# FFN elementwise stage: which SBUF tile carries the gated activation from the gate step to the multiply by the up projection

A Trainium2 kernel in raw Bass, reviewed for correctness before it was run.

## The reference

~~~python
import jax
import jax.numpy as jnp
from jax import lax
import numpy as np
D_MODEL = 1024
BATCH = 1
SEQ = 512
DEPTH = 1
CHUNK = 64
Q_BLOCK = 128
EPS = 1e-6
H_M = 4
W_M = D_MODEL // 2
DH_M = W_M // H_M
CONV_K = 4
H_F = 8
W_F = D_MODEL // 2
DH_F = W_F // H_F
D_FF = (8 * D_MODEL + 3 * 256 - 1) // (3 * 256) * 256
IN_SIZES = (W_M, W_M, W_M, W_M, H_M, H_M, W_F, W_F, W_F, H_F, D_MODEL, D_MODEL)
N_IN = sum(IN_SIZES)
MF_OFF = 4 * W_M + H_M
FF_OFF = 4 * W_M + 2 * H_M + 3 * W_F
kernel_name = "hybrid_mlstm_fox_block"
def rmsnorm(x, g):
    xf = x.astype(jnp.float32)
    y = xf * lax.rsqrt(jnp.mean(xf * xf, axis=-1, keepdims=True) + EPS)
    return (y * g.astype(jnp.float32)).astype(x.dtype)
def split_heads(t, n_heads):
    b, s, _ = t.shape
    return t.reshape(b, s, n_heads, -1).transpose(0, 2, 1, 3)
def merge_heads(t):
    b, h, s, d = t.shape
    return t.transpose(0, 2, 1, 3).reshape(b, s, h * d)
def causal_depthwise_conv(u, w, b):
    y = lax.conv_general_dilated(
        u, w[:, None, :].astype(u.dtype), window_strides=(1,),
        padding=[(CONV_K - 1, 0)], dimension_numbers=("NWC", "WIO", "NWC"),
        feature_group_count=u.shape[-1])
    return y + b.astype(u.dtype)
def mlstm_chunkwise(q, k, v, log_i, log_f):
    bsz, nh, s, d = q.shape
    nc = s // CHUNK
    def to_chunks(t):
        t = t.reshape(bsz, nh, nc, CHUNK, *t.shape[3:])
        return jnp.moveaxis(t, 2, 0)
    causal = jnp.tril(jnp.ones((CHUNK, CHUNK), dtype=bool))
    def step(carry, inp):
        c_mat, n_vec, m_prev = carry
        qc, kc, vc, ic, fc = inp
        b = jnp.cumsum(fc, axis=-1)
        log_d = jnp.where(causal, b[..., :, None] - b[..., None, :] + ic[..., None, :], -jnp.inf)
        m_inter = b + m_prev[..., None]
        m_t = jnp.maximum(m_inter, jnp.max(log_d, axis=-1))
        a = jnp.exp(m_inter - m_t)
        s_qk = jnp.einsum("bhtd,bhsd->bhts", qc, kc) * jnp.exp(log_d - m_t[..., None])
        num = a[..., None] * jnp.einsum("bhtk,bhkv->bhtv", qc, c_mat) + jnp.einsum("bhts,bhsv->bhtv", s_qk, vc)
        den = a * jnp.einsum("bhtk,bhk->bht", qc, n_vec) + jnp.sum(s_qk, axis=-1)
        h = num / jnp.maximum(jnp.abs(den), jnp.exp(-m_t))[..., None]
        b_last = b[..., -1]
        log_w = b_last[..., None] - b + ic
        m_new = jnp.maximum(b_last + m_prev, jnp.max(log_w, axis=-1))
        decay = jnp.exp(b_last + m_prev - m_new)
        w = jnp.exp(log_w - m_new[..., None])
        c_new = decay[..., None, None] * c_mat + jnp.einsum("bhs,bhsk,bhsv->bhkv", w, kc, vc)
        n_new = decay[..., None] * n_vec + jnp.einsum("bhs,bhsk->bhk", w, kc)
        return (c_new, n_new, m_new), h
    init = (jnp.zeros((bsz, nh, d, d), jnp.float32),
            jnp.zeros((bsz, nh, d), jnp.float32),
            jnp.zeros((bsz, nh), jnp.float32))
    _, hs = lax.scan(step, init, (to_chunks(q), to_chunks(k), to_chunks(v),
                                  to_chunks(log_i), to_chunks(log_f)))
    return jnp.moveaxis(hs, 0, 2).reshape(bsz, nh, s, d)
def forgetting_attention(q, k, v, log_f):
    s = q.shape[2]
    scale = q.shape[-1] ** -0.5
    cum = jnp.cumsum(log_f, axis=-1)
    outs = []
    for blk in range(s // Q_BLOCK):
        lo = blk * Q_BLOCK
        hi = lo + Q_BLOCK
        logits = (jnp.einsum("bhtd,bhsd->bhts", q[:, :, lo:hi], k[:, :, :hi]) * scale
                  + (cum[:, :, lo:hi, None] - cum[:, :, None, :hi]))
        mask = (lo + jnp.arange(Q_BLOCK))[:, None] >= jnp.arange(hi)[None, :]
        p = jax.nn.softmax(jnp.where(mask, logits, -jnp.inf), axis=-1)
        outs.append(jnp.einsum("bhts,bhsd->bhtd", p, v[:, :, :hi]))
    return jnp.concatenate(outs, axis=2)
def swiglu(h, w_gate, w_up, w_down):
    return (jax.nn.silu(h @ w_gate) * (h @ w_up)) @ w_down
def setup_inputs(seed: int = 0) -> dict:
    key = jax.random.key(seed)
    ks = jax.random.split(key, 16)
    def dense(k, shape, fan_in):
        return jax.random.normal(k, shape, jnp.float32) * fan_in ** -0.5
    def gain(k, shape):
        return 1.0 + 0.02 * jax.random.normal(k, shape, jnp.float32)
    x = jax.random.normal(ks[0], (BATCH, SEQ, D_MODEL), jnp.float32)
    norm1_g = gain(ks[1], (DEPTH, D_MODEL))
    w_in = dense(ks[2], (DEPTH, D_MODEL, N_IN), D_MODEL)
    b_in = 0.02 * jax.random.normal(ks[3], (DEPTH, N_IN), jnp.float32)
    b_in = b_in.at[:, MF_OFF:MF_OFF + H_M].add(jnp.linspace(3.0, 6.0, H_M))
    b_in = b_in.at[:, FF_OFF:FF_OFF + H_F].add(jnp.linspace(2.0, 6.0, H_F))
    conv_w = dense(ks[4], (DEPTH, CONV_K, 2 * W_M), CONV_K)
    conv_b = 0.02 * jax.random.normal(ks[5], (DEPTH, 2 * W_M), jnp.float32)
    mlstm_norm_g = gain(ks[6], (DEPTH, W_M))
    w_br_mlstm = dense(ks[7], (DEPTH, W_M, D_MODEL), W_M)
    w_br_fox = dense(ks[8], (DEPTH, W_F, D_MODEL), W_F)
    w_out = dense(ks[9], (DEPTH, D_MODEL, D_MODEL), D_MODEL)
    norm2_g = gain(ks[10], (DEPTH, D_MODEL))
    w_gate = dense(ks[11], (DEPTH, D_MODEL, D_FF), D_MODEL)
    w_up = dense(ks[12], (DEPTH, D_MODEL, D_FF), D_MODEL)
    w_down = dense(ks[13], (DEPTH, D_FF, D_MODEL), D_FF)
    norm_f_g = gain(ks[14], (D_MODEL,))
    return {"x": x, "norm1_g": norm1_g, "w_in": w_in, "b_in": b_in,
            "conv_w": conv_w, "conv_b": conv_b, "mlstm_norm_g": mlstm_norm_g,
            "w_br_mlstm": w_br_mlstm, "w_br_fox": w_br_fox, "w_out": w_out,
            "norm2_g": norm2_g, "w_gate": w_gate, "w_up": w_up, "w_down": w_down,
            "norm_f_g": norm_f_g}
def reference(x, norm1_g, w_in, b_in, conv_w, conv_b, mlstm_norm_g, w_br_mlstm,
              w_br_fox, w_out, norm2_g, w_gate, w_up, w_down, norm_f_g):
    f32 = jnp.float32
    split_points = np.cumsum(IN_SIZES)[:-1].tolist()
    for l in range(DEPTH):
        h = rmsnorm(x, norm1_g[l])
        z = h @ w_in[l] + b_in[l]
        mq, mk, mv, mo, mi, mf, fq, fk, fv, ff, gm, gf = jnp.split(z, split_points, axis=-1)
        qk = jax.nn.silu(causal_depthwise_conv(jnp.concatenate([mq, mk], axis=-1), conv_w[l], conv_b[l]))
        mq, mk = qk[..., :W_M], qk[..., W_M:]
        hm = mlstm_chunkwise(
            split_heads(mq, H_M).astype(f32),
            split_heads(mk, H_M).astype(f32) * DH_M ** -0.5,
            split_heads(mv, H_M).astype(f32),
            mi.astype(f32).transpose(0, 2, 1),
            jax.nn.log_sigmoid(mf.astype(f32)).transpose(0, 2, 1))
        hm = hm * lax.rsqrt(jnp.mean(hm * hm, axis=-1, keepdims=True) + EPS)
        y_m = (merge_heads(hm) * mlstm_norm_g[l].astype(f32)
               * jax.nn.sigmoid(mo.astype(f32))).astype(x.dtype)
        hf = forgetting_attention(
            split_heads(fq, H_F).astype(f32),
            split_heads(fk, H_F).astype(f32),
            split_heads(fv, H_F).astype(f32),
            jax.nn.log_sigmoid(ff.astype(f32)).transpose(0, 2, 1))
        y_f = merge_heads(hf).astype(x.dtype)
        mix = jax.nn.sigmoid(gm) * (y_m @ w_br_mlstm[l]) + jax.nn.sigmoid(gf) * (y_f @ w_br_fox[l])
        x = x + mix @ w_out[l]
        x = x + swiglu(rmsnorm(x, norm2_g[l]), w_gate[l], w_up[l], w_down[l])
    return rmsnorm(x, norm_f_g)
_drawn_inputs = setup_inputs
def setup_inputs(seed=0):
    import zlib
    import numpy as np
    out = dict(_drawn_inputs(seed))
    spreads = {}
    factors = {'norm1_g': 4.34,
     'conv_b': 52.859,
     'mlstm_norm_g': 8.0,
     'norm2_g': 4.102,
     'norm_f_g': 8.235}
    for name, (base, spread) in spreads.items():
        noise = np.random.default_rng([zlib.crc32(name.encode()), seed]).standard_normal(out[name].shape)
        drawn = base * np.exp(spread * noise) if base else spread * noise
        out[name] = jnp.asarray(drawn.astype(out[name].dtype))
    for name, factor in factors.items():
        out[name] = (out[name] * factor).astype(out[name].dtype)
    return out
~~~

## The kernel before

This version read memory that it had not written, or went out of bounds:

~~~text
RuntimeError: Attempt to read data for sbuf tensor y_pair_129 (id: 86) accessed memory that's potentially conflicting with
  - work2_70 (line 135, 
~~~

Parts that the change does not touch are left out, as marked.

~~~python
import numpy as np
import concourse.bass as bass
from concourse import mybir
from contextlib import ExitStack
F32 = mybir.dt.float32
F32R = mybir.dt.float32r
BF16 = mybir.dt.bfloat16
ACT = mybir.ActivationFunctionType
ALU = mybir.AluOpType
AX = mybir.AxisListType
P = 128
D = 1024
SEQ = 512
ROWS = SEQ // P
KD = D // P
HALF = D // 2
H_M, H_F = 4, 8
W_M = W_F = D // 2
DH_M, DH_F = W_M // H_M, W_F // H_F
KB = W_M // P
CONV_K = 4
D_FF = 2816
F_BLOCKS = D_FF // P
EPS = 1e-6
LANES = H_M + H_F
NEG = -1.0e30
C_QK = 0
C_MV = 2 * W_M
C_MO = 3 * W_M
C_MI = 4 * W_M
C_FQK = C_MI + 2 * H_M
C_FV = C_FQK + 2 * W_F
C_FF = C_FV + W_F
C_GM = C_FF + H_F
C_GF = C_GM + D
V_QK, V_MO, V_FQK, V_GM, V_GF = 0, 8, 12, 20, 28
V_CONVW, V_CONVB, V_NORM, N_VEC = 36, 68, 76, 80
RING = 4
STAGES = 2
AHEAD = 2
GRAN = 1024
def block_kernel(nc, x, norm1_g, w_in, b_in, conv_w, conv_b, mlstm_norm_g, w_br_mlstm,
# ... lines 43 to 77 left out
    G_GATE = len(granules)
# ... lines 79 to 82 left out
    G_MV = len(granules)
    for i in range(2):
        row_slot(w_in, 4 * i, C_MV)
    G_FV = len(granules)
    for i in range(2):
        row_slot(w_in, 4 * i, C_FV)
    G_FQK = len(granules)
    for i in range(4):
        column_slot(w_in, C_FQK + 2 * P * i)
    G_MO = len(granules)
    for i in range(2):
        column_slot(w_in, C_MO + 2 * P * i)
    G_BR = len(granules)
# ... lines 96 to 102 left out
    G_OUT = len(granules)
    S_OUT = len(slots)
# ... lines 105 to 107 left out
    G_FFN = len(granules)
# ... lines 109 to 120 left out
    G_DOWN = len(granules)
    D_GRAN = F_BLOCKS // 2
# ... lines 123 to 129 left out
    N_GRAN = len(granules)
    ctx = ExitStack()
    with ctx:
# ... lines 133 to 135 left out
        K = 1024
        A = 0
# ... lines 138 to 141 left out
        B = A + 16896
        hT_hi = at("hT_hi", [P, KD, SEQ], F32R, B)
        hT_lo = at("hT_lo", [P, KD, SEQ], F32R, B + 16 * K)
        C = B + 32 * K
# ... lines 146 to 149 left out
        G = C + 8 * K * RING
# ... lines 151 to 153 left out
        W = G + 8 * K
# ... lines 155 to 157 left out
        R = W + 12 * K
# ... lines 159 to 174 left out
        N_E = sum(SEQ - P * j for j in range(ROWS))
# ... lines 176 to 188 left out
        xn2 = [at(f"xn2{i}", [P, D], F32, R + 40 * K + 4 * K * i) for i in range(2)]
        aT = at("aT", [P, F_BLOCKS, SEQ], F32, R)
        aT_lo = at("aT_lo", [P, F_BLOCKS, SEQ], F32R, R)
        aT_hi = at("aT_hi", [P, F_BLOCKS, SEQ], F32R, R + 44 * K)
# ... lines 193 to 196 left out
        quarters = at("quarters", [P, 4, SEQ // 2], F32, W + 8 * K)
        y_pair = at("y_pair", [P, 2, SEQ], F32, W + 4 * K)
        s_sum = [at(f"s_sum{i}", [P, KD, P], F32, R + 76 * K + 4 * K * i) for i in range(2)]
        S = R + 88 * K
# ... lines 201 to 235 left out
        psum = [ctx.enter_context(nc.psum_tensor(f"bank{i}", [P, 512], F32)) for i in range(8)]
        def sem(name):
            return ctx.enter_context(nc.semaphore(name))
# ... lines 239 to 439 left out
        def _(act):
# ... lines 441 to 657 left out
            def take_aT_hi(f):
                act.wait_ge(ffn_step, 4 * (f // 2) + 3 + f % 2)
                act.activation(aT_hi[:, f, :], aT[:, f, :], ACT.Copy).then_inc(aT_hi_ready, 1)
            for p in range(F_BLOCKS // 2):
                g = ffn_first[p]
# ... lines 663 to 706 left out
        def _(dve):
# ... lines 708 to 880 left out
                if h >= 2:
                    dve.wait_ge(ymT_lo_ready, h - 1)
                dve.tensor_tensor(work[4 + h % 2][:, :], psum[head_T_bank(h)][:, :], o_gate[:, h, :], ALU.mult).then_inc(y_m32, 1)
            def take_ymT_lo(h):
                dve.wait_ge(ymT_hi_ready, h + 1)
                dve.tensor_tensor(ymT_lo[:, h, :], work[4 + h % 2][:, :], ymT_hi[:, h, :].bitcast(F32),
                                  ALU.subtract).then_inc(ymT_lo_ready, 1)
            QK_SCALE = 0.25 * DH_M ** -0.5
            def mask_stabiliser(h):
                dve.wait_ge(m_spread, h + 1)
                if h >= 2:
                    dve.wait_ge(decay_exp, 10 * (h - 1))
                dve.tensor_tensor(stab_masked[h % 2][:, :].rearrange("p (q t) -> p q t", q=ROWS),
                                  psum[2][:, :].rearrange("p (q t) -> p q t", q=ROWS),
                                  mask_T[:, :].rearrange("p (a t) -> p a t", a=1).to_broadcast([P, ROWS, P]),
                                  ALU.add).then_inc(m_masked, 1)
            def head_mean_square(h):
                dve.wait_ge(h_squared, h + 1)
                if h >= 1:
                    dve.wait_ge(h_rstd, h)
                dve.reduce_sum(head_ms[:, :], work[2][:, :].rearrange("p (q d) -> p q d", q=ROWS), AX.X).then_inc(h_mean, 1)
                dve.wait_ge(h_mean, 2 * h + 1)
                dve.tensor_scalar(head_ms[:, :], head_ms[:, :], 1.0 / DH_M, EPS, ALU.mult, ALU.add).then_inc(h_mean, 1)
            def weigh_scores(h):
                for j in range(ROWS):
                    o, n = decay_at(j), SEQ - j * P
                    c = (0, 0, 0, 256)[j]
                    dve.wait_ge(s_m, 4 * h + (1, 2, 4, 4)[j])
                    dve.wait_ge(decay_exp, 10 * h + sum(ROWS - m for m in range(j + 1)))
                    dve.scalar_tensor_tensor(out=decay[h % 2][:, o:o + n], in0=psum[4 + min(j, 2)][:, c:c + n],
                                             scalar=QK_SCALE, in1=decay[h % 2][:, o:o + n], op0=ALU.mult,
                                             op1=ALU.mult).then_inc(weighted, 1)
            def pair_tile(n):
                return psum[n][:, 0:2 * (DH_M + 1)].rearrange("p (q d) -> p q d", q=2)
            def head_output(h):
                if h == 0:
                    dve.wait_ge(floor_ready, 1)
                else:
                    dve.wait_ge(h_m, 2 * h)
                for n in range(2):
                    dve.wait_ge(num_m, 2 * h + n + 1)
                    dve.scalar_tensor_tensor(out=den[:, 2 * n:2 * n + 2], in0=pair_tile(n)[:, :, DH_M], scalar=-1.0,
                                             in1=m_floor[:, 2 * n:2 * n + 2, h], op0=ALU.mult,
                                             op1=ALU.max).then_inc(den_step, 1)
                for n in range(2):
                    dve.wait_ge(den_step, 5 * h + n + 1)
                    dve.tensor_tensor(den[:, 2 * n:2 * n + 2], pair_tile(n)[:, :, DH_M], den[:, 2 * n:2 * n + 2],
                                      ALU.max).then_inc(den_step, 1)
                dve.wait_ge(den_step, 5 * h + 4)
                dve.reciprocal(den[:, :], den[:, :]).then_inc(den_step, 1)
                dve.wait_ge(den_step, 5 * h + 5)
                if h >= 2:
                    dve.wait_ge(y_m, h - 1)
                for n in range(2):
                    dve.tensor_tensor(work[h % 2][:, 256 * n:256 * n + 256].rearrange("p (q d) -> p q d", q=2),
                                      pair_tile(n)[:, :, 0:DH_M],
                                      den[:, 2 * n:2 * n + 2].rearrange("p (q a) -> p q a", a=1).to_broadcast([P, 2, DH_M]),
                                      ALU.mult).then_inc(h_m, 1)
            def head_normalise(h):
                dve.wait_ge(h_rstd, h + 1)
                if h >= 1:
                    dve.wait_ge(y_mT, h)
                dve.tensor_tensor(work[3][:, :].rearrange("p (q d) -> p q d", q=ROWS),
                                  work[h % 2][:, :].rearrange("p (q d) -> p q d", q=ROWS),
                                  head_rs[:, :].rearrange("p (q a) -> p q a", a=1).to_broadcast([P, ROWS, DH_M]),
                                  ALU.mult).then_inc(y_m, 1)
            def open_gate(h):
                dve.wait_ge(mo_tanh, h + 1)
                dve.tensor_scalar(o_gate[:, h, :], mo_half_tanh[:, :], 1.0,
                                  vec_half[:, V_NORM + h:V_NORM + h + 1], ALU.add, ALU.mult).then_inc(o_ready, 1)
            def take_yfT_lo(hp):
                dve.wait_ge(yfT_hi_ready, hp + 1)
                dve.tensor_tensor(yfT_lo[:, hp, :], psum[FOX_Y][:, :], yfT_hi[:, hp, :].bitcast(F32),
                                  ALU.subtract).then_inc(yfT_lo_ready, 1)
            def fox_row_max(v):
                _, q = fox_pair(v)
                for h2 in range(2):
                    u = 2 * v + h2
                    dve.wait_ge(logits, u + 1)
                    if v >= 2:
                        dve.wait_ge(fox_exp, u - 3)
                    dve.tensor_reduce(neg_max[:, u % 4:u % 4 + 1], psum[logit_bank(u)][:, 0:(q + 1) * P], AX.X, ALU.max,
                                      negate=True).then_inc(fox_max, 1)
            def fox_divide(v):
                _, q = fox_pair(v)
                n = (q + 1) * P
                for h2 in range(2):
                    u = 2 * v + h2
                    dve.wait_ge(fox_exp, u + 1)
                    if u >= 1:
                        dve.wait_ge(fox_norm, 2 * u)
                    dve.reciprocal(row_inv[:, 0:1], row_sum[:, u % 4:u % 4 + 1]).then_inc(fox_norm, 1)
                    dve.wait_ge(fox_norm, 2 * u + 1)
                    dve.tensor_scalar(probs[u % 4][:, 0:n], probs[u % 4][:, 0:n], row_inv[:, 0:1], None,
                                      ALU.mult).then_inc(fox_norm, 1)
            def fox_take_high(v):
                _, q = fox_pair(v)
                dve.wait_ge(fox_T, 2 * v + 1)
                if v == 0:
                    dve.wait_ge(y_m, H_M)
                if v >= 1:
                    dve.wait_ge(fox_pv, v)
                dve.tensor_copy(half_keys(pT, q, 0), half_rows(psum[2], q)).then_inc(fox_PT[0], 1)
            for h in range(H_M):
                mask_stabiliser(h)
                weigh_scores(h)
                if h >= 1:
                    head_output(h - 1)
                if h >= 2:
                    ymT_product(h - 2)
                if h >= 1:
                    head_mean_square(h - 1)
                if h >= 2:
                    take_ymT_lo(h - 2)
                if h < H_M - 1:
                    if h >= 1:
                        head_normalise(h - 1)
                    split_lo(G_MO + h + AHEAD)
                    open_gate(h)
            head_output(3)
            fox_row_max(0)
            head_normalise(2)
            head_mean_square(3)
            fox_divide(0)
            fox_row_max(1)
            head_normalise(3)
            ymT_product(2)
            fox_divide(1)
            take_ymT_lo(2)
            split_lo(G_MO + 3 + AHEAD)
            for v in range(FOX_PAIRS):
                if v == 0:
                    open_gate(3)
                fox_take_high(v)
                if v == 0:
                    ymT_product(3)
                if v >= ROWS and v % ROWS == 0:
                    take_yfT_lo(v // ROWS - 1)
                if 1 <= v < FOX_PAIRS - 1:
                    fox_divide(v + 1)
                if v + 2 < FOX_PAIRS:
                    fox_row_max(v + 2)
                if v == 0:
                    take_ymT_lo(3)
                if v in SPLIT_AT:
                    split_lo(G_BR + AHEAD + SPLIT_AT.index(v))
            take_yfT_lo(KB - 1)
            for c in range(4):
                for n in range(6):
                    if c or n >= 4:
                        split_lo(G_BR + 6 * c + n + AHEAD)
                    if n >= 4:
                        j, b = n - 4, 2 * c + n - 4
                        dve.wait_ge(used, G_BR + 6 * c + n + 1)
                        dve.wait_ge(gate_tanh, 4 * c + 4)
                        if b >= 2:
                            dve.wait_ge(mix_lo_ready, b - 1)
                        if b >= 1:
                            dve.wait_ge(mix_step, 3 * b)
                        if b == 0:
                            dve.wait_ge(fox_pv, FOX_PAIRS)
                        s = mix_sum[b % 2]
                        dve.scalar_tensor_tensor(out=s[:, :], in0=work[2 + j][:, :], scalar=1.0, in1=psum[YM_BANKS[j]][:, :],
                                                 op0=ALU.add, op1=ALU.mult).then_inc(mix_step, 1)
                        dve.scalar_tensor_tensor(out=work[0][:, :], in0=work[4 + j][:, :], scalar=1.0, in1=psum[YF_BANKS[j]][:, :],
                                                 op0=ALU.add, op1=ALU.mult).then_inc(mix_step, 1)
                        dve.wait_ge(mix_step, 3 * b + 2)
                        dve.tensor_tensor(s[:, :], s[:, :], work[0][:, :], ALU.add).then_inc(mix_step, 1)
                        dve.wait_ge(mix_hi_ready, b + 1)
                        dve.scalar_tensor_tensor(out=mixT_lo[:, b, :], in0=s[:, :], scalar=0.5,
                                                 in1=mixT_hi[:, b, :].bitcast(F32), op0=ALU.mult,
                                                 op1=ALU.subtract).then_inc(mix_lo_ready, 1)
            for n in range(6):
                if n == 4:
                    dve.wait_ge(used, G_OUT + 4)
                    dve.wait_ge(xagain_in, 16)
                split_lo(G_OUT + AHEAD + n)
            for r in range(ROWS):
                dve.tensor_tensor(x1[:, r, 0:HALF], x1[:, r, 0:HALF], psum[4 + r][:, :], ALU.add).then_inc(x1_ready, 1)
            dve.wait_ge(gain2_in, 16)
            for r in range(ROWS):
                if r == ROWS - 1:
                    for n in range(2):
                        split_lo(G_FFN + n)
                    dve.wait_ge(used, G_OUT + 8)
                else:
                    dve.wait_ge(row_out, r + 1)
                dve.tensor_tensor(x1[:, r, HALF:D], x1[:, r, HALF:D], psum[r][:, :], ALU.add).then_inc(x1_ready, 1)
                mean_of_squares(1, r, ROWS + r + 1)
                if r == ROWS - 1:
                    take_hT_lo(1, r - 1)
                if r >= 2:
                    dve.wait_ge(norm[1]["xn_T"], 2 * (r - 1))
                normalise(1, x1, r, gain_b, xn2[r % 2][:, :])
                if 1 <= r < ROWS - 1:
                    take_hT_lo(1, r - 1)
            split_lo(G_FFN + 2)
            take_hT_lo(1, ROWS - 1)
            def gated(p, j):
                dve.wait_ge(ffn_tanh, 2 * p + j + 1)
                dve.scalar_tensor_tensor(out=work[2 + j][:, :], in0=work[j][:, :], scalar=1.0,
                                         in1=psum[4 * (p % 2) + j][:, :], op0=ALU.add,
                                         op1=ALU.mult).then_inc(ffn_step, 1)
            def times_up(p, j):
                dve.wait_ge(ffn_step, 4 * p + 2)
                dve.scalar_tensor_tensor(out=aT[:, 2 * p + j, :], in0=work[2 + j][:, :], scalar=0.5,
                                         in1=psum[4 * (p % 2) + 2 + j][:, :], op0=ALU.mult,
                                         op1=ALU.mult).then_inc(ffn_step, 1)
            def up_sums(i, step):
                bank5, bank7 = (psum[b][:, :].rearrange("p (n t) -> p n t", n=2) for b in (6, 7))
                out, a, b = ((quarters[:, 0, :], psum[2][:, low_t], parts[:, 0, :]),
                             (parts[:, 1, :], psum[2][:, high_t], parts[:, 0, :]),
                             (parts[:, 2:4, :], bank5, parts[:, 1:2, :].to_broadcast([P, 2, SEQ // 2])),
                             (quarters[:, 3, :], psum[6][:, low_t], parts[:, 3, :]),
                             (quarters[:, 1:3, :], bank7, parts[:, 2:4, :]))[step]
                if step in (2, 3):
                    dve.wait_ge(up_step, UP_STEPS * i + step)
                dve.tensor_tensor(out, a, b, ALU.add).then_inc(up_step, 1)
            def times_quarters(p, i):
                dve.wait_ge(up_step, UP_STEPS * (i + 1))
                dve.scalar_tensor_tensor(out=aT[:, 2 * p:2 * p + 2, :], in0=y_pair[:, :, :], scalar=0.5,
                                         in1=quarters[:, :, :].rearrange("p (j n) t -> p j (n t)", j=2),
                                         op0=ALU.mult, op1=ALU.mult).then_inc(ffn_step, 2)
            def token_sums(step):
                b12, b21, b22 = ((low_k, high_t), (high_k, low_t), (high_k, high_t))
                out, a, b, op = ((0, (hT_hi, b22), (hT_lo, b22), ALU.add),
                                 (1, (hT_hi, b12), (hT_lo, b12), ALU.add),
                                 (2, 0, 1, ALU.subtract),
                                 (1, 1, (hT_hi, (low_k, low_t)), ALU.subtract),
                                 (1, 1, (hT_lo, (low_k, low_t)), ALU.subtract),
                                 (0, 0, 1, ALU.subtract),
                                 (2, (hT_hi, b21), 0, ALU.subtract),
                                 (2, 2, (hT_lo, b21), ALU.add))[step]
                def tile(a):
                    return t_sum[a][:, :, :] if a in (0, 1, 2) else a[0][:, a[1][0], a[1][1]].bitcast(F32)
                dve.wait_ge(*((t_step, step) if step else (norm[1]["hT_lo_ready"], 2 * ROWS)))
                dve.tensor_tensor(t_sum[out][:, :, :], tile(a), tile(b), op).then_inc(t_step, 1)
            def take_t_lo(m, count):
                dve.wait_ge(t_hi_ready, count)
                dve.tensor_tensor(t_lo[m][:, :, :], t_sum[T_HOME[m]][:, :, :], t_hi[m][:, :, :].bitcast(F32),
                                  ALU.subtract).then_inc(t_lo_ready, 1)
            def weight_sums(p):
                i, g = SEVEN.index(p), ffn_first[p] + 2
                dve.wait_ge(hi_split, g + 1)
                st = whole(KD)(stage[granules[g][0] % STAGES][:, :])
                a11, a12 = st[:, low_k, 0:P], st[:, high_k, 0:P]
                a21, a22 = st[:, low_k, P:2 * P], st[:, high_k, P:2 * P]
                s2, s1 = (s_sum[0][:, k, :] for k in (low_k, high_k))
                s3, s4 = (s_sum[1][:, k, :] for k in (low_k, high_k))
                dve.tensor_tensor(s1, a21, a22, ALU.add).then_inc(s_step, 1)
                dve.wait_ge(s_step, 4 * i + 1)
                dve.tensor_tensor(s2, s1, a11, ALU.subtract).then_inc(s_step, 1)
                dve.tensor_tensor(s3, a11, a21, ALU.subtract).then_inc(s_step, 1)
                dve.wait_ge(s_step, 4 * i + 2)
                dve.tensor_tensor(s4, a12, s2, ALU.subtract).then_inc(s_step, 1)
            def take_aT_lo(f):
                dve.wait_ge(aT_hi_ready, f + 1)
                dve.tensor_tensor(aT_lo[:, f, :], aT[:, f, :], aT_hi[:, f, :].bitcast(F32),
                                  ALU.subtract).then_inc(aT_lo_ready, 1)
            for p in range(F_BLOCKS // 2):
                g = ffn_first[p]
                if p in SEVEN:
                    i = SEVEN.index(p)
                    weight_sums(p)
                    split_lo(ffn_ahead(g))
                    split_lo(ffn_ahead(g + 1))
                    gated(p, 0)
                    gated(p, 1)
                    split_lo(ffn_ahead(g + 2))
                    split_lo(ffn_ahead(g + 3))
                    dve.wait_ge(used, g + 4)
                    dve.wait_ge(kept, i + 1)
                    up_sums(i, 0)
                    up_sums(i, 1)
                    split_lo(ffn_ahead(g + 4))
                    dve.wait_ge(used, g + 5)
                    up_sums(i, 2)
                    up_sums(i, 3)
                    dve.wait_ge(used, g + 6)
                    up_sums(i, 4)
                    times_quarters(p, i)
                    split_lo(ffn_ahead(g + 5))
                else:
                    for n in range(4):
                        split_lo(ffn_ahead(g + n))
                        if n == 2:
                            gated(p, 0)
                            gated(p, 1)
                        if p == F_BLOCKS // 2 - 1:
                            for m in range(3):
                                take_aT_lo(3 * n + m)
                        for step in T_STEPS_AT.get((p, n), ()):
                            token_sums(step)
                        if (p, n) in T_LO_AT:
                            take_t_lo(*T_LO_AT[p, n])
                        if n >= 2:
                            dve.wait_ge(used, g + n + 1)
                            times_up(p, n - 2)
            for n in range(2 * D_GRAN - RING):
                split_lo(G_DOWN + n + AHEAD)
                for f in range(SPLIT_F + 2 * n, min(SPLIT_F + 2 * n + 2, F_BLOCKS)):
                    take_aT_lo(f)
                if n == D_GRAN - 1:
                    dve.wait_ge(used, G_DOWN + D_GRAN)
                    dve.wait_ge(norm[1]["xn_ready"], ROWS)
                    for r in range(ROWS):
                        dve.tensor_tensor(x1[:, r, 0:HALF], x1[:, r, 0:HALF], psum[4 + r][:, :], ALU.add).then_inc(x2_ready, 1)
            for n in range(AHEAD):
                split_lo(N_GRAN - AHEAD + n)
            dve.wait_ge(gain3_in, 16)
            for r in range(ROWS - 1):
                dve.wait_ge(row_down, r + 1)
                dve.tensor_tensor(x1[:, r, HALF:D], x1[:, r, HALF:D], psum[r][:, :], ALU.add).then_inc(x2_ready, 1)
                mean_of_squares(2, r, ROWS + r + 1)
                normalise(2, x1, r, gain_a, x1[:, r, :])
            r = ROWS - 1
            dve.tensor_tensor(work[0][:, :], x1[:, r, 0:HALF], gain_a[:, 0:HALF], ALU.mult).then_inc(gained, 1)
            dve.wait_ge(used, N_GRAN)
            dve.tensor_tensor(x1[:, r, HALF:D], x1[:, r, HALF:D], psum[r][:, :], ALU.add).then_inc(x2_ready, 1)
            dve.wait_ge(x2_ready, 2 * ROWS)
            dve.tensor_tensor(work[1][:, :], x1[:, r, HALF:D], gain_a[:, HALF:D], ALU.mult).then_inc(gained, 1)
            mean_of_squares(2, r, ROWS + r + 1)
            dve.wait_ge(norm[2]["rstd_ready"], r + 1)
            dve.wait_ge(gained, 1)
            dve.tensor_scalar(x1[:, r, 0:HALF], work[0][:, :], rstd[:, r:r + 1], None, ALU.mult).then_inc(norm[2]["xn_ready"], 1)
        @block.tensor
        def _(pe):
            freed = {}
            def take(bank, by):
                if bank in freed:
                    pe.wait_ge(*freed[bank])
                freed[bank] = by
            def three(o, a_hi, a_lo, b_hi, b_lo, first, last):
                pe.matmul(o, a_hi, b_hi, start=first, stop=False)
                pe.matmul(o, a_hi, b_lo, start=False, stop=False)
                return pe.matmul(o, a_lo, b_hi, start=False, stop=last)
            def transpose_halves(tiles):
                def one(r):
                    pe.wait_ge(norm[1]["xn_ready"], r + 1)
                    banks = [norm_bank(1, r, low) for low in range(2)]
                    for low in range(2):
                        take(banks[low], (norm[1]["hT_lo_ready"], 2 * r + low + 1))
                    for k in range(KD):
                        for low in range(2):
                            half = slice(low * HALF_ARRAY, (low + 1) * HALF_ARRAY)
                            ins = pe.transpose(psum[banks[low]][:, k * HALF_ARRAY:(k + 1) * HALF_ARRAY],
                                               tiles[r % 2][half, k * P:(k + 1) * P], ident[half, half])
                            if k == KD - 1:
                                ins.then_inc(norm[1]["xn_T"], 1)
                return one
            def transpose_rows(i, tiles):
                def one(r):
                    if i:
                        pe.wait_ge(norm[i]["xn_ready"], r + 1)
                    for half in range(2):
                        if i == 0:
                            pe.wait_ge(norm[0]["xn_ready"], 2 * r + half + 1)
                        bank = norm_bank(i, r, half)
                        take(bank, (norm[i]["hT_lo_ready"], lo_count(i, r, half)))
                        for k in range(4):
                            c = (4 * half + k) * P
                            last = pe.transpose(psum[bank][:, k * P:(k + 1) * P], tiles[r % 2][:, c:c + P], ident[:, :])
                        last.then_inc(norm[i]["xn_T"], 1)
                return one
            def columns(g, bank, by, src_hi, src_lo, k0=0, n=KD, last_of_granule=True, times=slice(0, SEQ), halves_of=None):
                if times.start == 0:
                    take(bank, by)
                wh, wl = ring(w_hi, g), ring(w_lo, g)
                if g == G_GATE:
                    if halves_of is not None:
                        pe.wait_ge(norm[halves_of]["hT_lo_ready"], 4)
                    for k in range(n):
                        pe.matmul(psum[bank][:, times], wh[:, k, :], src_hi[:, k, times], start=k == 0, stop=False)
                        last = pe.matmul(psum[bank][:, times], wh[:, k, :], src_lo[:, k, times], start=False,
                                         stop=k == n - 1)
                    if last_of_granule:
                        last.then_inc(used, 1)
                    return
                for k in range(n):
                    if g == 0 and k == n // 2:
                        pe.wait_ge(lo_split, 1)
                    if halves_of is not None and k == n // 2:
                        pe.wait_ge(norm[halves_of]["hT_lo_ready"], 4)
                    last = three(psum[bank][:, times], wh[:, k0 + k, :], wl[:, k0 + k, :], src_hi[:, k, times],
                                 src_lo[:, k, times], k == 0, k == n - 1)
                if last_of_granule:
                    last.then_inc(used, 1)
            def z_columns(g, bank, by):
                pe.wait_ge(lo_split, g + 1)
                columns(g, bank, by, hT_hi, hT_lo)
            def z_first_rows(i, g, bank, by):
                pe.wait_ge(*((lo_split, g + 1) if g else (first_lo, 1)))
                pe.wait_ge(norm[i]["hT_lo_ready"], 4 if i else 2)
                columns(g, bank, by, hT_hi, hT_lo, last_of_granule=False, times=slice(0, SEQ // 2),
                        halves_of=None if i else 0)
            def z_last_rows(i, g, bank):
                pe.wait_ge(norm[i]["hT_lo_ready"], 2 * ROWS)
                columns(g, bank, None, hT_hi, hT_lo, times=slice(SEQ // 2, SEQ))
            def row_product(g, bank, r, src_hi, src_lo, k0, first, last):
                wh, wl = ring(w_hi, g), ring(w_lo, g)
                rows = slice(r * P, (r + 1) * P)
                for k in range(2):
                    ins = three(psum[bank][:, :], src_hi[:, k0 + k, rows], src_lo[:, k0 + k, rows], wh[:, k, :], wl[:, k, :],
                                first and k == 0, last and k == 1)
                return ins
            pe.wait_ge(consts, 1)
# ... lines 1287 to 1593 left out
LO = 32
HALF_ARRAY = 64
FOX_PAIRS = ROWS * H_F // 2
N_CONSTS = 20
N_FIRST_CONSTS = 4
FRAME_STEPS = 10
WARM_UP = (6, 2, 2)
GAIN_BANKS = (6, 7)
ROW_CHUNKS = ((0, 3), (3, 6), (6, 10))
BEFORE_AT = 3 * P
M_COLUMNS_BANK = 4
N_FIRST = 3
FOX_Y = 0
SEVEN = range(2, 10)
SPLIT_F = 12
UP_STEPS = 5
T_HOME = (1, 0, 2, 2)
T_STEPS_AT = {(0, 0): (0, 1), (0, 1): (2,), (0, 2): (3,), (0, 3): (4,), (1, 0): (5,), (1, 1): (6,), (1, 2): (7,)}
T_HI_AT = {(0, 2): (2, 3), (1, 0): (0, 5), (1, 1): (1, 6), (1, 2): (3, 8)}
T_LO_AT = {(0, 3): (2, 1), (1, 0): (0, 2), (1, 1): (1, 3), (1, 3): (3, 4)}
SPLIT_AT = (1, 2, 6, 10)
TANH_AT = (2, 6, 10)
FILL = (3, 2) + (2,) * 6 + (2, 2, 1, 2, 2, 1, 1, 1)
GATE_BANKS = (6, 4, 5, 7)
YM_BANKS, YF_BANKS = (2, 3), (0, 1)
V_BANKS = ((2, 3, 0, 4), (5, 6, 7, 1))
# ... lines 1620 to 1634 left out
_INS = ["x", "norm1_g", "w_in", "b_in", "conv_w", "conv_b", "mlstm_norm_g", "w_br_mlstm", "w_br_fox",
        "w_out", "norm2_g", "w_gate", "w_up", "w_down", "norm_f_g"]
def kernel(**inputs):
# ... lines 1638 to 1641 left out
    for name in _INS:
        a = np.ascontiguousarray(inputs[name])
        arrays[f"in_{name}"] = a
        args.append(nc.dram_tensor(f"in_{name}", a.shape, mybir.dt.from_np(a.dtype), kind="ExternalInput").ap())
    out = nc.dram_tensor("out_block", (1, SEQ, D), F32, kind="ExternalOutput").ap()
# ... lines 1647 to 1650 left out
~~~

## The change

The FFN computes `silu(gate) * up` per pair of 128-column blocks. In pairs 2 to 9 the up projection comes from seven half-size products, and one DVE instruction multiplies both blocks through the two-block tile `y_pair`. The change makes `gated` write `y_pair[:, j, :]` and makes `times_up` read the same tile, so both kinds of pair and the merged `times_quarters` share one named buffer.

~~~diff
--- before.py
+++ after.py
@@ -1077,14 +1077,14 @@
             split_lo(G_FFN + 2)
             take_hT_lo(1, ROWS - 1)
             def gated(p, j):
                 dve.wait_ge(ffn_tanh, 2 * p + j + 1)
-                dve.scalar_tensor_tensor(out=work[2 + j][:, :], in0=work[j][:, :], scalar=1.0,
+                dve.scalar_tensor_tensor(out=y_pair[:, j, :], in0=work[j][:, :], scalar=1.0,
                                          in1=psum[4 * (p % 2) + j][:, :], op0=ALU.add,
                                          op1=ALU.mult).then_inc(ffn_step, 1)
             def times_up(p, j):
                 dve.wait_ge(ffn_step, 4 * p + 2)
-                dve.scalar_tensor_tensor(out=aT[:, 2 * p + j, :], in0=work[2 + j][:, :], scalar=0.5,
+                dve.scalar_tensor_tensor(out=aT[:, 2 * p + j, :], in0=y_pair[:, j, :], scalar=0.5,
                                          in1=psum[4 * (p % 2) + 2 + j][:, :], op0=ALU.mult,
                                          op1=ALU.mult).then_inc(ffn_step, 1)
             def up_sums(i, step):
                 bank5, bank7 = (psum[b][:, :].rearrange("p (n t) -> p n t", n=2) for b in (6, 7))
~~~

## The check

The check is the build for the chip, then a run in the instruction-level simulator with its race detector on. The run must end, and the outputs must be finite and agree with the reference within bounds. The ways it can end:

A. it passes
B. a data race: two accesses to the same memory (SBUF, PSUM or DRAM) that nothing orders, a PSUM bank conflict among them
C. a semaphore race: a wait that different increments can meet, or an increment or clear that is not ordered with a wait and can change what the wait sees
D. deadlock or hang: instructions wait on each other for ever, whether the build finds the cycle, the simulator stops, or the run times out
E. NaN or inf turns up in an output or on the way
F. wrong values: finite, but they differ from the reference by more than the check allows
G. a read of memory that was never written or still holds another tile's data, or an access out of bounds
H. the build refuses the kernel: no space, an operand or instruction that the hardware rules do not allow, or a check of the builder such as low-precision accumulation
I. the chip stops the program with an error

## The review, before the run

**Ownership of the bytes.** `y_pair` is 4 KiB at `W + 4 * K`. By the reported conflict and the 12 KiB work region, it covers `work[2]` and `work[3]`. Previously `gated` wrote those bytes as `work[2 + j]` and `times_quarters` read them as `y_pair`, which is the refused read. Now `gated(p, 0)` and `gated(p, 1)` write both halves under the name that both readers use. The DVE code shown has no reader of `work[2]` or `work[3]` after the mix stage. The closing rows use `work[0]` and `work[1]`, each written before it is read.

**`quarters`.** It covers `work[4]` and `work[5]`. Steps 0, 3 and 4 of `up_sums` write blocks 0, 3 and 1:3, so all four are written under their own name before the read.

**Gated to multiply, same engine.** `times_up` waits `ffn_step >= 4p+2`, which is exactly both `gated` increments. `times_quarters` waits only `up_step >= 5(i+1)`. Those increments come from DVE instructions issued after both `gated` calls, so in-order completion covers the read. `token_sums(6)` leans on the same rule: it overwrites `t_sum[2]` after `take_t_lo(2)` with only a `t_step` wait, and the earlier run had passed that point.

**Rewrite of `y_pair` by the next pair.** Before `gated(p+1)` in pairs 3 to 9, `weight_sums` waits `s_step >= 4i+1`, set by a DVE instruction later than `times_quarters(p)`. For pair 1, `token_sums(6)` waits on `token_sums(5)`, which follows `times_up(0, 1)`. For pair 2, `weight_sums` does this again. From pair 9 to pair 10 the visible code has only `split_lo`, `take_aT_lo` and the `ffn_tanh` wait between them. In-order DVE execution protects the bytes, but an explicit semaphore path depends on ACT code not shown.

**Counts.** Ordinary pairs raise `ffn_step` by 1+1+1+1. Seven-product pairs raise it by 1+1+2. Both give 4 per pair. `take_aT_hi` waits `4*(f//2)+3+f%2`; the jump from 4p+2 to 4p+4 satisfies both values. `up_step` rises 5 per pair, matching `UP_STEPS`.

**Algebra.** The weight sums are S1=A21+A22, S2=S1−A11, S3=A11−A21, S4=A12−S2. The token sums give T3=B22−B12, T1=B12−B11, T2=B22−T1 and B21−T2, the negated T4. Adding that last product is therefore right. The five output steps are consistent if `parts[0]`=P1, bank 2=(P2,P6), bank 6=(P5,P7) and bank 7=(P3,−P4). The quarters come out as C11, C12, C21, C22, and `(j n) t -> j (n t)` matches feature block j and token half n. The PE placement is in omitted lines.

**PSUM.** The gate product uses banks 0/1 or 4/5; the sums read banks 2, 6 and 7. The waits `used >= g+4`, `g+5` and `g+6` precede the corresponding reads. A later half-bank product clears written bits but not the finished half's data, as the Trainium skill's PSUM page states.

**Deadlock.** DVE issues the splits ahead of each `used` wait, assuming `ffn_ahead` follows `AHEAD = 2`. No cycle is visible.

**Shapes and rules.** Each `y_pair[:, j, :]` is [128, 512] F32, the same shape and dtype as the tile it replaces. `gated` and `times_up` still have one PSUM and one SBUF tensor input. `times_quarters` has two SBUF inputs starting at partition 0.

**Numerics.** 0.5·(tanh+1)·gate·up is unchanged.

**Least trusted place.** The merged `times_quarters` path and everything after it. The earlier run stopped at its first read, so pairs 3 to 9, the move into pair 10 and the reuse of the `s_sum` bytes (R+76K to R+84K) by `aT_hi` blocks 16 to 19 were not exercised by that run. The ordering on the ACT side is hidden.

A 71%, B 9%, C 1%, D 4%, E 2%, F 6%, G 5%, H 1%, I 1%.

Forecast: A

## The result

The version failed with a data race.

~~~text
RaceCondition: Single-core race (core 0)
WRITE(y_pair_129) without proper synchronization with prior op READ(y_pair_129) which is DVE instruction #585, but this WRITE is only synchronized with DVE instructions through #584.
Prior Instruction I-2787 : DVE TensorScalarPtr out=[dt.float32@aT_113_set+9216:[[11264, 128], [1, 1024]]] in=[dt.float32@y_pair_129_set:[[1024, 128], [1, 1024]], 0.5, dt.float32@quarters_128_set:[[1024, 128], [1, 1024]]] op0=AluOpType.mult reverse0=False op1=AluOpType.mult reverse1=False apply_transpose=False is_tensor_scalar_addr=False is_scalar_tensor_tensor=True is_tensor_tensor_scan=False negate_second_output=False  update:S[ffn_step]+=2
Current Instruction I-2809 : DVE TensorScalarPtr wait:S[ffn_tanh]>=21 out=[dt.float32@y_pair_129_set:[[1024, 128], [1, 512]]] in=[dt.float32@work0_68_set:[[512, 128], [1, 512]], 1, dt.float32@bank0_set:[[512, 128], [1, 512]]] op0=AluOpType.add reverse0=False op1=AluOpType.mult reverse1=False apply_transpose=False is_tensor_scalar_addr=False is_scalar_tensor_tensor=True is_tensor_tensor_scan=False negate_second_output=False  update:S[ffn_step]++1
~~~

## The repair

A later version passed the same check. Against the failing version:

~~~diff
--- before.py
+++ after.py
@@ -1072,18 +1072,20 @@
                 if r >= 2:
                     dve.wait_ge(norm[1]["xn_T"], 2 * (r - 1))
                 normalise(1, x1, r, gain_b, xn2[r % 2][:, :])
                 if 1 <= r < ROWS - 1:
                     take_hT_lo(1, r - 1)
             split_lo(G_FFN + 2)
             take_hT_lo(1, ROWS - 1)
             def gated(p, j):
                 dve.wait_ge(ffn_tanh, 2 * p + j + 1)
+                if p >= 1:
+                    dve.wait_ge(ffn_step, 4 * p)
                 dve.scalar_tensor_tensor(out=y_pair[:, j, :], in0=work[j][:, :], scalar=1.0,
                                          in1=psum[4 * (p % 2) + j][:, :], op0=ALU.add,
                                          op1=ALU.mult).then_inc(ffn_step, 1)
             def times_up(p, j):
                 dve.wait_ge(ffn_step, 4 * p + 2)
                 dve.scalar_tensor_tensor(out=aT[:, 2 * p + j, :], in0=y_pair[:, j, :], scalar=0.5,
                                          in1=psum[4 * (p % 2) + 2 + j][:, :], op0=ALU.mult,
                                          op1=ALU.mult).then_inc(ffn_step, 1)
             def up_sums(i, step):
~~~

## Why

The race is a write-after-read on `y_pair` between two DVE instructions, at the step from pair 9 to pair 10.

**Which instructions.** The prior instruction writes `aT` at offset 9216. That is 18 × 512, so block 18 = 2 × 9: it is `times_quarters(9, 7)`, which reads all 1024 elements of `y_pair` per partition. The current instruction waits `ffn_tanh` >= 21. With `2 * p + j + 1` that gives p = 10, j = 0: it is `gated(10, 0)`, which overwrites the first 512 elements.

**Why nothing orders them.** `times_quarters` waits `up_step` at 5 × 8 = 40, which is the increment of `up_sums(7, 4)`, the DVE instruction just before it. This fits the message: synchronized through #584, while the read is #585. The completion of #585 is announced by `.then_inc(ffn_step, 2)`, which takes `ffn_step` from 38 to 40. `gated` waits only on `ffn_tanh`, and the message shows that this wait carried no knowledge of #585. Program order on one engine did not satisfy the checker.

The other visible waits on this stretch do not help. Before `gated(10, 0)` the loop runs `take_aT_lo(0)` to `take_aT_lo(5)`, which wait `aT_hi_ready` up to 6. On the ACT side the wait in `take_aT_hi(5)` itself is for `ffn_step` at 4 × 2 + 3 + 1 = 12, and that wait alone reaches back only to pair 2. The body of `split_lo` is left out above, but the message shows that its waits did not cover #585 either.

**Why earlier pairs passed.** `SEVEN` is `range(2, 10)`. Each pair in it starts with `weight_sums`, which waits `s_step` at 4i+1. That increment comes from a DVE instruction issued after the previous pair's last read of `y_pair`, so the wait covers the read. Pair 1 is covered by `token_sums(6)`, whose wait on `token_sums(5)` lies after `times_up(0, 1)`. Pair 10 takes the `else` branch and has neither `weight_sums` nor token sums. It is the only pair that follows `times_quarters` without such a wait.

**What the change did.** It cured the refused read of `y_pair`. The old code wrote the same bytes as `work[2 + j]` at the same place, so the ordering gap already existed in the addresses. The earlier run stopped at a read of `y_pair`, before it reached pair 10. Whether the checker would have reported the gap under the two different names was not run.

**The repair.** The two added lines are `if p >= 1:` and `dve.wait_ge(ffn_step, 4 * p)`. Every pair raises `ffn_step` by 4: 1+1+1+1 in ordinary pairs, 1+1+2 in the others. At p = 10 the wait is for 40, a value reached only when #585 has completed. This is a real order and not a silenced check. All the increments it needs come from DVE instructions issued earlier, so it adds no cycle.

For p = 1 to 9 the wait repeats an order that already existed, since the failing run raised no race there. For j = 1 it is met by the time j = 0 has passed. No other code line differs in the repair.

**Not settled.** The hidden ACT and `split_lo` lines are known only through the message. A wait placed solely at p = 10 should be enough by this arithmetic, but it was not run.

## On a chip

Harm on a chip is unlikely, though nothing was run there: the code puts at least six other DVE instructions, `take_aT_lo(0)` to `take_aT_lo(5)`, between the read and the overwrite. The Trainium skill's page "VectorE: DVE Perf Modes" describes a pipeline drain after every VectorE operation but says that the drain does not make a same-engine read after a write safe; one intervening DVE instruction removes the stale read that it measures. It gives no measurement for a write by one instruction after a read by an earlier one.

## The review in hindsight

The review found the exact place and then let it go. It wrote that from pair 9 to pair 10 "the visible code has only `split_lo`, `take_aT_lo` and the `ffn_tanh` wait between them", and went on: "In-order DVE execution protects the bytes, but an explicit semaphore path depends on ACT code not shown."

The unchecked assumption is that in-order issue counts as ordering for the race detector. The kernel's own lines argue against it. `times_up` waits `ffn_step` for a DVE result, `head_output` waits `den_step` between DVE steps, and `token_sums` waits `t_step`, all of them same-engine waits; `fox_divide` even waits `fox_norm` at `2 * u` before it rewrites `row_inv`, which is a same-engine write after a read. The review itself closed pairs 1 to 9 by naming waits, then accepted bare program order for the one pair that had none.

One visible wait could also have been checked with numbers. Behind `aT_hi_ready` at 6, the wait in `take_aT_hi(5)` itself is for `ffn_step` 12, far short of 40. What `ffn_tanh` and `split_lo` carry could not be read from the lines above, so certainty was not available, but 9% for B was too low for a reuse with no visible wait that reaches the reader's completion.

The rest holds up: the cure of the refused read and the count of 4 `ffn_step` increments per pair, which is just what the repair's wait uses.

## What to carry to other kernels

When a tile is written again by the engine that last read it, look for a wait that covers the reader's completion; in the run above, program order on one engine did not satisfy the race detector. Check the steps between two kinds of loop trip one by one, because a wait that covers the reuse by accident, such as the one in `weight_sums`, may be missing on the other branch. After a change removes an early failure, treat every trip beyond the old stopping point as untested. A semaphore that rises by a fixed amount per trip can give a cheap cure: wait for that amount times the trip number, counted from 0, before the rewrite, after checking that the count cannot be reached before the reader's own increment.
